# A change to a kernel

A Trainium2 kernel in Tile. Each change is traced through the code before it is run; then its result is given, and at the end why.

## The inputs

From the reference program:

~~~python
D_MODEL = 1024
BATCH = 1
SEQ = 128
DEPTH = 2
DEC_BATCH = 1
DEC_SEQ = 512
PAST_LEN = 128
GRID_W = 64
D_A = D_MODEL
HEAD_A = 64
H_A = D_A // HEAD_A
N_DIR = 2
W_LORA = 64
A_LORA = 64
G_LORA = 128
D_B = D_MODEL
CHUNK = 128
H_B = 8
HEAD_B = D_B // H_B
D_FF = 4 * D_MODEL
C_RWKV = 3 * D_A + N_DIR * (W_LORA + A_LORA) + G_LORA
D_IN = C_RWKV + 2 * D_B + 2 * D_MODEL
N_MOD = 6
EPS = 1e-6
GN_EPS = 64e-5
DECAY_SCALE = math.exp(-0.5)
kernel_name = 'hybrid_rwkv7_gmlp_diffusion_step'
_first_inputs = setup_inputs
_narrow_inputs = setup_inputs
~~~

The reference program's inputs, by name, type and shape:

~~~text
x_prompt: float32 [1, 128, 1024]
x_sample: float32 [1, 512, 1024]
state_rwkv: float32 [1, 2, 2, 16, 64, 64]
c: float32 [1, 1024]
c_ctx: float32 [1024]
w_ada: float32 [2, 1024, 6144]
b_ada: float32 [2, 6144]
norm1_g: float32 [2, 1024]
norm2_g: float32 [2, 1024]
w_in: float32 [2, 1024, 7552]
mu_shift: float32 [2, 3456]
w0: float32 [2, 2, 1024]
w_up: float32 [2, 2, 64, 1024]
a0: float32 [2, 2, 1024]
a_up: float32 [2, 2, 64, 1024]
g_up: float32 [2, 128, 1024]
k_k: float32 [2, 1024]
k_a: float32 [2, 1024]
r_k: float32 [2, 16, 64]
lnx_g: float32 [2, 1024]
lnx_b: float32 [2, 1024]
w_branch_a: float32 [2, 1024, 1024]
ln_v_g: float32 [2, 1024]
w_s: float32 [2, 8, 128, 128]
b_s: float32 [2, 8, 128]
w_branch_b: float32 [2, 1024, 1024]
w_out: float32 [2, 1024, 1024]
w1: float32 [2, 1024, 4096]
w2: float32 [2, 4096, 1024]
final_g: float32 [1024]
~~~

## The kernel

This version passes the check below. Parts that the changes do not touch are left out, as marked.

~~~python
import math
from contextlib import ExitStack
import concourse.bass as bass
from concourse import mybir
F32 = mybir.dt.float32
F32R = mybir.dt.float32r
AF = mybir.ActivationFunctionType
ALU = mybir.AluOpType
PSUM = bass.MemoryType.PSUM
DRAM = bass.MemoryType.DRAM
DM = 1024
TP = 128
TS = 512
T = TP + TS
HT = T // 2
NK = DM // 128
DEPTH = 2
NPAIR = 8
L = 64
NCH = T // L
DFF = 4 * DM
DS = math.exp(-0.5)
EPS = 1e-6
GN_EPS = 64e-5
KK_EPS = 1e-12
MU, W0, A0, KKC, KAC, RKC, LNG, LNB, LVG, N1G, N2G, BADA = 0, 27, 43, 59, 67, 75, 83, 91, 99, 107, 115, 123
NPAR = 171
# ... lines 28 to 34 stand in the diff
    nc = tc.nc
    ctx = ExitStack()
    with ctx:
        glob = ctx.enter_context(tc.tile_pool(name="glob", bufs=1))
        wpool = ctx.enter_context(tc.tile_pool(name="wpool", bufs=2))
        acts = ctx.enter_context(tc.tile_pool(name="acts", bufs=1))
        dram = ctx.enter_context(tc.tile_pool(name="dram", bufs=1, space=DRAM))
        psd = ctx.enter_context(tc.tile_pool(name="psd", bufs=2, space=PSUM))
        psr = ctx.enter_context(tc.tile_pool(name="psr", bufs=2, space=PSUM))
        def G(shape, name, dt=F32):
            return glob.tile(shape, dt, name=name, tag=name)
# ... lines 46 to 57 left out
        for half in range(2):
            s = slice(64 * half, 64 * half + 64)
# ... lines 60 to 63 left out
        cb = {}
# ... lines 65 to 69 left out
        def pv(t):
            return t.rearrange("p (x t) -> p x t", x=2)
# ... lines 72 to 79 left out
        def dense_ps():
            return psd.tile([128, 2, 512], F32, tag="d", name="dps")
        def load_w(src, eng=None, pool=wpool):
            raw = wpool.tile([128, 512], F32, tag="raw", name="raw", bufs=3)
            nc.sync.dma_start(raw, src)
            hi = pool.tile([128, 512], F32R, tag="hi", name="hi", bufs=2)
            nc.scalar.activation(hi, raw, AF.Copy)
            lo = pool.tile([128, 512], F32R, tag="lo", name="lo", bufs=2)
            (eng or nc.vector).tensor_tensor(lo, raw, hi.bitcast(F32), ALU.subtract)
            return hi, lo
# ... lines 90 to 97 left out
        def dense(src, xh, xl, nb=2, engs=(None, None)):
            ps = dense_ps()
            for kb in range(nb):
                wh, wl = load_w(src[:, kb * 512:(kb + 1) * 512], engs[kb % 2])
                mm_block(ps, wh, wl, xh, xl, 4 * kb, kb == 0, kb == nb - 1)
            return ps
        def f32mm(ps, lhsT, rhs, start=True, stop=True):
            for n in range(2):
                nc.tensor.matmul(ps[:, n, 0:HT], lhsT, rhs[:, n * HT:(n + 1) * HT], start=start, stop=stop)
        def split(hi, lo, x, eng=None):
            nc.scalar.activation(hi, x, AF.Copy)
            (eng or nc.vector).tensor_tensor(lo, x, hi.bitcast(F32), ALU.subtract)
        def new_acts():
            return (acts.tile([128, NK, T], F32R, tag="ah", name="ah"), acts.tile([128, NK, T], F32R, tag="al", name="al"))
# ... lines 112 to 114 left out
        def silu_c(scr):
            sc_bc = sc_cur[0] = scr.tile([128, 2, DM], F32, tag="sc", name="sc")
            for v in range(2):
                nc.sync.dma_start(sc_bc[:, v, :], I["cc"][v:v + 1, :].to_broadcast([128, DM]))
            th = scr.tile([128, DM], F32, tag="wjunk", name="silu")
            for v in range(2):
                nc.scalar.activation(th, sc_bc[:, v, :], AF.Tanh, scale=0.5)
                nc.vector.scalar_tensor_tensor(th, th, 1.0, sc_bc[:, v, :], ALU.add, ALU.mult)
                nc.vector.tensor_scalar(sc_bc[:, v, :], th, 0.5, None, ALU.mult)
# ... lines 124 to 126 left out
        def mod_setup(l):
            pars[l] = glob.tile([128, NPAR], F32, tag="par", name=f"par{l}")
            nc.sync.dma_start(pars[l], I["par"][l])
            dp = dpars[l] = G([128, DPAR], f"dpar{l}")
            p = pars[l]
            nc.vector.tensor_scalar(dp[:, 0:27], p[:, MU:MU + 27], -1.0, 1.0, ALU.mult, ALU.add)
            nc.vector.tensor_scalar(dp[:, 27:59], p[:, W0:W0 + 32], 0.5, None, ALU.mult)
# ... lines 134 to 141 stand in the diff
                nc.vector.tensor_tensor_reduce(junk, wt, sc_cur[0][:, v, :], 1.0, 0.0, ALU.mult, ALU.add, mods[l][:, j, v:v + 1])
        def mod_early(l):
            mod_bias(l, 0, 16)
            mod_gain(l, 0)
        def mod_late(l):
            m = mods[l]
            mod_bias(l, 16, 48)
            mod_gain(l, 1)
            nc.vector.tensor_scalar(m[:, 16:24], m[:, 16:24], 0.5, None, ALU.mult)
        def mod_bias(l, a, b):
            m = mods[l]
            nc.vector.tensor_tensor(m[:, a:b], m[:, a:b], pars[l][:, BADA + a:BADA + b].unsqueeze(2).to_broadcast([128, b - a, 2]), ALU.add)
        def mod_gain(l, part):
# ... lines 155 to 157 left out
            nc.vector.scalar_tensor_tensor(m[:, a + 8:a + 16], m[:, a + 8:a + 16], 1.0, gain.unsqueeze(2).to_broadcast([128, 8, 2]), ALU.add, ALU.mult)
        def hs(n):
            return slice(n * HT, (n + 1) * HT)
        def vpieces(n):
            return [(0, 0, TP), (1, TP, HT)] if n == 0 else [(1, HT, T)]
        def sumsq(x, k, acc, scr, halves=(0, 1)):
            w = slice(halves[0] * HT, (halves[-1] + 1) * HT)
# ... lines 165 to 170 left out
        class Rms:
# ... lines 172 to 178 left out
                ps = psr.tile([128, HT], F32, tag="pu", name="rps")
# ... lines 180 to 192 left out
            def norm(self, x, acc, l, part, n, hh, hl):
                rs = self.rstd(acc, n)
                m = mods[l]
                for k in range(NK):
                    t = self.scr.tile([128, T], F32, tag="nt", name="nt", bufs=3)
                    A = [m[:, 24 * part + 8 + k, v:v + 1] for v in range(2)]
                    B = [m[:, 24 * part + k, v:v + 1] for v in range(2)]
# ... lines 200 to 206 left out
                    else:
# ... lines 208 to 211 left out
                        nc.gpsimd.tensor_tensor(hl[:, k, w], t[:, w], hh[:, k, w].bitcast(F32), ALU.subtract)
        def dense_half(ps, src, xh, xl, n, nb=2):
            for kb in range(nb):
                wh, wl = load_w(src(kb))
                for k in range(4):
                    for j, (w, x) in enumerate(((wh, xh), (wh, xl), (wl, xh))):
                        nc.tensor.matmul(ps[:, n, 0:HT], w[:, k * 128:(k + 1) * 128], x[:, 4 * kb + k, hs(n)],
                                         start=(kb == 0 and k == 0 and j == 0), stop=(kb == nb - 1 and k == 3 and j == 2))
        def wsrc(w):
            return lambda kb: w[:, kb * 512:(kb + 1) * 512]
        def dense_pair(w0, w1, xh, xl, nb=2, after=None):
            pss = [dense_ps(), dense_ps()]
            for n in range(2):
                for ps, w in zip(pss, (w0, w1)):
                    dense_half(ps, w, xh, xl, n, nb)
                    if after:
                        after(ps, (w0, w1).index(w), n)
            return pss
        def residual(ps, x, l, gate, k, halves=(0, 1)):
            m = mods[l]
            for n in halves:
                for v, lo, hi in vpieces(n):
                    pp = ps[:, n, lo - n * HT:hi - n * HT]
                    nc.vector.scalar_tensor_tensor(x[:, k, lo:hi], pp, m[:, gate + k, v:v + 1], x[:, k, lo:hi], ALU.mult, ALU.add)
        xd = [dram.tile([128, NK, T], F32, name=f"xd{l}") for l in range(depth + 1)]
        bd = dram.tile([NK, 128, T], F32, name="bd")
# ... lines 238 to 243 stand in the diff
            raw = com.tile([128, T], F32, tag="f", name="zraw", bufs=3)
            if isinstance(ps, list):
                for n in range(2):
                    nc.scalar.activation(raw[:, hs(n)], ps[n][:, 0:HT], AF.Copy)
                    nc.scalar.activation(out[:, hs(n)], ps[n][:, 0:HT], AF.Identity, scale=dpars[l][:, col:col + 1])
            else:
                nc.scalar.activation(pv(raw), ps[:, :, 0:HT], AF.Copy)
                nc.scalar.activation(pv(out), ps[:, :, 0:HT], AF.Identity, scale=dpars[l][:, col:col + 1])
            z = cnt[0][cnt[1] % len(cnt[0])]
            cnt[1] += 1
            nc.sync.dma_start(z[0::2, 1:TP], raw[0::2, 0:TP - 1])
            nc.sync.dma_start(z[1::2, 0:TP - 1], raw[1::2, 1:TP])
            zg = z[:, TP:T].rearrange("p (r c) -> p r c", c=L)
            rg = raw[:, TP:T].rearrange("p (r c) -> p r c", c=L)
            nc.sync.dma_start(zg[0::4, :, 1:L], rg[0::4, :, 0:L - 1])
            nc.sync.dma_start(zg[1::4, :, 0:L - 1], rg[1::4, :, 1:L])
            nc.sync.dma_start(z[2::4, TP + L:T], raw[2::4, TP:T - L])
            nc.sync.dma_start(z[3::4, TP:T - L], raw[3::4, TP + L:T])
            nc.vector.scalar_tensor_tensor(out, z, pars[l][:, MU + col:MU + col + 1], out, ALU.mult, ALU.add)
        for l in range(depth):
            mark("n1")
            if l == 0:
                with tc.tile_pool(name="n1", bufs=1) as scr:
                    cT = scr.tile([128, NK, 2], F32, tag="cT", name="cT")
                    nc.sync.dma_start(cT, I["ccT"])
                    x = scr.tile([128, NK, T], F32, tag="x", name="x")
                    rms = Rms(scr)
                    nps = [psr.tile([128, 512], F32, tag="pu", name="nps") for _ in range(2)]
# ... lines 272 to 283 left out
                    hh, hl = new_acts()
# ... lines 285 to 287 left out
                    def z_weights(kb):
                        for b in range(3):
                            raw = scr.tile([128, 512], F32, tag="zr", name="zr", bufs=2)
                            nc.sync.dma_start(raw, I["win"][0, 24 + b][:, kb * 512:(kb + 1) * 512])
                            zw[b, kb] = [scr.tile([128, 512], F32R, tag=f"z{q}{b}{kb}", name=f"z{q}{b}{kb}") for q in range(2)]
                            split(*zw[b, kb], raw, nc.gpsimd)
                    zps = [dense_ps(), dense_ps()]
                    zps = [[t[:, n] for n in range(2)] for t in zps] + [[psr.tile([128, 512], F32, tag="pu", name="zps") for _ in range(2)]]
                    def mods_of(k):
                        wt = scr.tile([128, NK, 128], F32, tag="wadaT", name="wadaT", bufs=4)
# ... lines 298 to 306 left out
                    def norm_of(k):
                        t = scr.tile([128, T], F32, tag="nt", name="nt", bufs=3)
                        nc.gpsimd.tensor_tensor(t, x[:, k], rms.rs, ALU.mult)
                        for v, (a, b) in enumerate(((0, TP), (TP, T))):
                            nc.scalar.activation(t[:, a:b], t[:, a:b], AF.Identity, scale=mods[0][:, 8 + k, v:v + 1], bias=mods[0][:, k, v:v + 1])
                        split(hh[:, k], hl[:, k], t)
                    def z_of(k):
                        for b in range(3):
                            wh, wl = zw[b, k // 4]
                            c = slice((k % 4) * 128, (k % 4) * 128 + 128)
                            for j, (w, h) in enumerate(((wh, hh), (wh, hl), (wl, hh))):
                                for n in range(2):
                                    nc.tensor.matmul(zps[b][n][:, 0:HT], w[:, c], h[:, k, hs(n)], start=(k == 0 and j == 0), stop=(k == NK - 1 and j == 2))
# ... lines 320 to 328 left out
            P, DP = pars[l], dpars[l]
            with tc.tile_pool(name=f"com{l}", bufs=1) as com:
                zs_fix = []
                for n in range(1):
                    z = com.tile([128, T], F32, tag=f"zs{n}", name=f"zs{n}")
                    nc.gpsimd.memset(z, 0.0)
                    zs_fix.append(z)
# ... lines 336 to 461 stand in the diff
                    vp = []
                    for n in range(2):
                        z = rw.tile([128, T + 128], F32, tag=f"vp{n}", name=f"vp{n}")
                        nc.gpsimd.memset(z[:, 0:64], 0.0)
                        nc.gpsimd.memset(z[:, T + 64:T + 128], 0.0)
                        vp.append(z)
# ... lines 468 to 476 stand in the diff
                        t = fix(f"TT{i % 2}", [128, 20, L])
                        if new:
                            nc.gpsimd.memset(t[32:64, :, 0:32], 0.0)
                            nc.gpsimd.memset(t[96:128, :, 0:32], 0.0)
                        return t
                    st_ = {}
                    pre = tc.keep_in_program_order(nc.scalar.preload_act_table_set("natural_log_exp_and_others"))
                    def lnexp(*a, **k):
                        with tc.issue_after(pre.ins):
                            nc.scalar.activation(*a, **k)
                    def krv_block(i, which):
                        S = st_.setdefault(i, {})
                        if which == 2:
                            out = vp[0][:, 64:64 + T]
                        else:
                            S["kr"[which]] = out = rw.tile([128, T], F32, tag="kr"[which], name="kr"[which])
# ... lines 493 to 503 stand in the diff
                        out = []
                        for n in range(2):
                            pg = psr.tile([128, HT], F32, tag="pu", name="pg")
                            nc.tensor.matmul(pg, ones_b, x[:, n * HT:(n + 1) * HT], start=True, stop=True)
                            out.append((pg, slice(n * HT, (n + 1) * HT)))
                        return out
                    def front(i):
                        S = st_[i]
                        k, r, v = S["k"], S["r"], vp[0][:, 64:64 + T]
                        kcol = P[:, KKC + i:KKC + i + 1]
                        sq = tmp("kksq")
                        nc.scalar.activation(sq, k, AF.Square, scale=kcol)
                        for pg, n in gsum(sq):
                            lnexp(sq[:, n], pg, AF.Ln, bias=cb["e12"])
                        lnexp(sq, sq, AF.Exp, scale=-0.5)
                        kkn = tmp("kkn", "kkn", 1)
                        nc.vector.scalar_tensor_tensor(kkn, k, kcol, sq, ALU.mult, ALU.mult)
                        wc = S["wc"] = rw.tile([128, 2, NCH], F32, tag="wc", name="wc", bufs=2)
                        S["LA"], S["GR"], S["BK"] = {}, {}, {}
                        kd = {}
                        yield "kk"
# ... lines 525 to 647 left out
                    def back(i):
                        S = st_[i]
                        SV = fix("SV", [128, 20, 2, L])
# ... lines 651 to 671 left out
                        late = None
# ... lines 673 to 677 left out
                        def y_mm(pu, cs, us):
# ... lines 679 to 682 left out
                            for d in range(2):
                                tok = cs[d] if d == 0 else NCH - 1 - cs[d]
                                dst = y[:, tok * L:(tok + 1) * L]
                                if d:
                                    dst = dst[:, ::-1]
# ... lines 688 to 692 left out
                        for p in [2, 0, 3, 1] + list(range(4, 10)):
                            cs = [cidx(d, p) for d in range(2)]
                            us = [cs[0], NCH + cs[1]]
                            both = slice(us[0], us[1] + 1, us[1] - us[0])
                            pu = psr.tile([128, 2, 4, L], F32, tag="pu", name="pu")
# ... lines 698 to 715 left out
                            if p != 9:
# ... lines 717 to 719 left out
                                for h in range(2):
                                    s = slice(64 * h, 64 * h + 64)
                                    if p == 1:
                                        dst = sw[s]
                                    else:
                                        v0, v1 = cidx(0, p + 1), NCH + cidx(1, p + 1)
                                        dst = SV[s, v0:v1 + 1:v1 - v0, h, :]
# ... lines 727 to 731 left out
                            late = (pu, cs, us)
# ... lines 733 to 736 left out
                        bv = ftmp("bvl")
                        nc.sync.dma_start(bv, bvd[i])
                        yr, y = y, tmp("yc")
                        for pg, n in gsum(yr):
                            nc.vector.scalar_tensor_tensor(y[:, n], pg, -1.0 / 64, yr[:, n], ALU.mult, ALU.add)
                        sq = yr
                        nc.scalar.activation(sq, y, AF.Square)
                        for pg, n in gsum(sq):
                            lnexp(sq[:, n], pg, AF.Ln, scale=1.0 / 64, bias=cb["gn"])
                        lnexp(sq, sq, AF.Exp, scale=-0.5)
                        yield "gn"
                        nc.vector.tensor_tensor(y, y, sq, ALU.mult)
                        nc.vector.scalar_tensor_tensor(y, y, P[:, LNG + i:LNG + i + 1], bv, ALU.mult, ALU.add)
                        nc.vector.scalar_tensor_tensor(y, y, P[:, LNB + i:LNB + i + 1], gs, ALU.add, ALU.mult)
                        if i < NPAIR - 1:
                            nc.sync.dma_start(yd[i], y)
                        else:
                            split(ya[0][:, i], ya[1][:, i], y)
                        yield "gn"
                    def adv(g, what, i):
                        mark(f"{what}{i}:")
                        if SP[what] is None:
                            return next(g, None)
                        with tc.high_priority(offset=SP[what]):
                            return next(g, None)
# ... lines 762 to 768 stand in the diff
                            for w in ws:
                                mark("krv")
# ... lines 771 to 785 stand in the diff
                        for nm, n in (("LA0", 3), ("LA1", 3), ("BK0", 2), ("BK1", 2), ("GR0", 2), ("GR1", 2), ("TT0", 2)):
                            t = rw.tile(list(fixed[nm].shape), F32R, tag=nm, name=nm)
                            flat = t.rearrange("p a b c -> p (a b c)") if len(t.shape) == 4 else t.rearrange("p a b -> p (a b)")
                            sp += [flat[:, j * T:(j + 1) * T] for j in range(n)]
                        bh, bl = sp[0::2], sp[1::2]
# ... lines 791 to 841 stand in the diff
                        x = xpool.tile([128, NK, T], F32, tag="x", name="x")
                        acc = xpool.tile([128, T], F32, tag="nacc", name="nacc")
                        mb = p3.tile([128, NK, T], F32, tag="mb", name="mb")
                        mh = p3.tile([128, NK, T], F32R, tag="mh", name="mh")
                        ml = p3.tile([128, NK, T], F32R, tag="ml", name="ml")
                        for m in range(NK):
                            ps = dense(I["wba"][l, m], *ya)
                            g = ftmp("ga")
                            nc.sync.dma_start(g, gd[0, m])
                            nc.scalar.activation(g, g, AF.Tanh, scale=0.5)
                            nc.vector.scalar_tensor_tensor(pv(g), pv(g), 1.0, ps[:, :, 0:HT], ALU.add, ALU.mult)
                            yb = p3.tile([128, T], F32, tag="pt", name="yb", bufs=6)
                            nc.sync.dma_start(yb, ybd[m])
                            gb = p3.tile([128, T], F32, tag="pt", name="gb", bufs=6)
                            nc.sync.dma_start(gb, gd[1, m])
                            nc.scalar.activation(gb, gb, AF.Tanh, scale=0.5)
                            nc.vector.scalar_tensor_tensor(mb[:, m], gb, 1.0, yb, ALU.add, ALU.mult)
                            nc.vector.tensor_tensor(mb[:, m], mb[:, m], g, ALU.add)
                            split(mh[:, m], ml[:, m], mb[:, m])
                        for k in range(NK):
                            nc.sync.dma_start(x[:, k], I["xT"][:, k] if l == 0 else xd[l][:, k])
                        for m in range(NK - 2):
                            ps = dense(I["wo"][l, m], mh, ml)
                            residual(ps, x, l, 16, m)
                            sumsq(x, m, acc, p3)
                        hh, hl = new_acts()
# ... lines 868 to 875 left out
                    with tc.tile_pool(name=f"ff{l}", bufs=1) as ff:
# ... lines 877 to 879 left out
                        for half in range(2):
                            fh = ff.tile([128, 16, T], F32R, tag="fh", name="fh")
                            fl_ = ff.tile([128, 16, T], F32R, tag="fl", name="fl")
                            for m in range(16):
                                if half == 0 and m < 2:
                                    if m == 0:
                                        pss = dense_pair(wsrc(I["w1"][l, 0]), wsrc(I["w1"][l, 1]), hh, hl)
# ... lines 887 to 901 left out
                            for m in range(NK - 2 * half):
                                ps = dense_ps()
                                for kb in range(4):
                                    wh, wl = load_w(w2src(m)(kb))
# ... lines 906 to 913 left out
                        if not last:
                            hh, hl = new_acts()
# ... lines 916 to 930 left out
def prep(inp):
# ... lines 932 to 945 left out
    win = pack(g["w_in"])
    zv = g["w_in"][:, :, cr + 1024:cr + 2048].reshape(DEPTH, 2, 4, 128, 4, 256).transpose(0, 4, 1, 3, 2, 5).reshape(DEPTH, 8, 128, 1024)
    A["win"] = np.concatenate([win[:, 0:35], zv, win[:, 43:59]], 1)
    A["wba"], A["wbb"], A["wo"] = pack(g["w_branch_a"]), pack(g["w_branch_b"]), pack(g["w_out"])
    A["w1"], A["w2"] = pack(g["w1"]), pack(g["w2"])
    A["wada"] = g["w_ada"].transpose(0, 2, 1).reshape(DEPTH, 48, 128, DM)
    A["wadaT"] = pack(g["w_ada"][:, :, 0:16 * 128])[0]
    A["ccT"] = A["cc"].T.reshape(NK, 128, 2).transpose(1, 0, 2)
    A["lora"] = np.stack([g["w_up"].reshape(DEPTH, 128, DM), g["a_up"].reshape(DEPTH, 128, DM), g["g_up"]], 2)
    A["par"] = np.concatenate([cols(g[n]) for n in ("mu_shift", "w0", "a0", "k_k", "k_a", "r_k", "lnx_g", "lnx_b", "ln_v_g", "norm1_g", "norm2_g", "b_ada")], 2)
    A["fing"] = g["final_g"].reshape(NK, 128).T
    A["wsT"] = g["w_s"].transpose(0, 3, 1, 2)
    A["bs"] = g["b_s"]
    A["st"] = g["state_rwkv"][0].transpose(0, 2, 4, 1, 3).reshape(DEPTH, NPAIR, 128, 2, 64)
    return {k: np.ascontiguousarray(v) for k, v in A.items()}
_OUT = {"y": (128, NK, T), "st": (DEPTH, NPAIR, 128, 2, 64)}
def kernel(**inputs):
    import numpy as np
    import concourse.bacc as _bacc
# ... lines 965 to 971 stand in the diff
        emit(tc, I, O)
    r = _run(nc, [{"in_" + k: a for k, a in arrays.items()}], core_ids=[0]).results[0]
    y = r["out_y"].transpose(1, 0, 2).reshape(DM, T).T
    st = r["out_st"].reshape(DEPTH, NPAIR, 2, 64, 2, 64).transpose(0, 4, 1, 2, 5, 3).reshape(1, DEPTH, 2, 16, 64, 64)
    return (np.ascontiguousarray(y[:TP])[None], np.ascontiguousarray(y[TP:])[None], np.ascontiguousarray(st))
~~~

## The check

Each version is built for the chip and then run in the instruction-level simulator with its race detector on. The run must end, and the outputs must be finite and agree with the reference within bounds. A version can fail by a data race, a semaphore race, a deadlock, NaN or inf, wrong values, a read of memory that it has not written, or a refusal by the build. The simulator fills memory that was never written with NaN and refuses most reads of bytes that still belong to an earlier tile. Tile gives a tile its slot at its first write; tiles of one tag take their slots in the order in which the code first writes them, while other ready work may be reordered; a deadlock over slots is found when the kernel is built.

## Change 1, to the kernel above

~~~diff
--- before.py
+++ after.py
@@ -28,7 +28,7 @@
 DPAR = 27 + 16 + 16 + 8 + 8
 SPLIT = (((0, NCH),), ((0, NCH),))
 GORD = (((0, 4), (4, 4), (8, 2)), ((0, 4), (8, 2), (4, 4)))
-SP = {'n': (3, 2, 1, 2, 2, 1, 0, 0, 3, 1), 'v': 1, 'k': 4, 'r': 7, 'kk': 7, 'F': 200, 'B': None, 't': 10, 'g0': 2, 'gn': (2, 2, 2, 1, 2, 2, 2, 1)}
+SP = {'n': (3, 2, 1, 2, 2, 1, 0, 0, 3, 1), 'v': 1, 'k': 4, 'r': 7, 'kk': 7, 'F': 200, 'B': None, 't': 10, 'g0': 2, 'gn': (2, 3, 3, 3, 3, 3, 3, 2)}
 def cidx(d, p):
     return p if d == 0 else (p + 8) % 10
 def emit(tc, I, O, depth=DEPTH, mark=lambda s: None):
@@ -134,8 +134,8 @@
             nc.vector.tensor_scalar(dp[:, 59:67], p[:, KAC:KAC + 8], 0.5, None, ALU.mult)
             nc.vector.tensor_scalar(dp[:, 67:75], p[:, KAC:KAC + 8], -0.5, 1.0, ALU.mult, ALU.add)
             mods[l] = G([128, 48, 2], f"mod{l}")
-        def mod_col(l, j, scr):
-            wt = scr.tile([128, DM], F32, tag="wada", name="wada", bufs=2)
+        def mod_col(l, j, scr, bufs=2):
+            wt = scr.tile([128, DM], F32, tag="wada", name="wada", bufs=bufs)
             nc.sync.dma_start(wt, I["wada"][l, j])
             junk = scr.tile([128, DM], F32, tag="wjunk", name="wjunk")
             for v in range(2):
@@ -238,6 +238,7 @@
         ybd = dram.tile([NK, 128, T], F32, name="ybd")
         gd = dram.tile([2, NK, 128, T], F32, name="gd")
         yd = dram.tile([NK, 128, T], F32, name="yd")
+        zud = dram.tile([NK, 128, T], F32, name="zud")
         bvd = dram.tile([NPAIR, 128, T], F32, name="bvd")
         ld = dram.tile([5, NPAIR, 128, T], F32, name="ld")
         def shift_mix(ps, col, out, l, com, cnt):
@@ -336,126 +337,6 @@
                 cnt = [zs_fix, 0]
                 def ftmp(name):
                     return com.tile([128, T], F32, tag="f", name=name, bufs=3)
-                mark("p1")
-                with tc.tile_pool(name=f"p1_{l}", bufs=1) as p1:
-                    lah = p1.tile([128, 3, T], F32R, tag="lah", name="lah")
-                    lal = p1.tile([128, 3, T], F32R, tag="lal", name="lal")
-                    late = iter(range(16, 48 if l == 0 else 16))
-                    if l == 0:
-                        silu_c(p1)
-                    def mod_some(n):
-                        for _, j in zip(range(n), late):
-                            mod_col(0, j, p1)
-                    for j in range(3):
-                        mod_some(0)
-                        if l == 0:
-                            ps = zps[j]
-                        elif j < 2:
-                            if j == 0:
-                                pss = dense_pair(wsrc(I["win"][l, 24]), wsrc(I["win"][l, 25]), hh, hl)
-                            ps = pss[j]
-                        else:
-                            ps = dense(I["win"][l, 24 + j], hh, hl)
-                        t = p1.tile([128, T], F32, tag="pt", name="lz", bufs=4)
-                        shift_mix(ps, 24 + j, t, l, com, cnt)
-                        if j == 0:
-                            nc.scalar.activation(t, t, AF.Tanh)
-                        elif j == 2:
-                            nc.scalar.activation(t, t, AF.Tanh, scale=0.5)
-                            nc.vector.tensor_scalar(t, t, 0.5, 0.5, ALU.mult, ALU.add)
-                        split(lah[:, j], lal[:, j], t)
-                    stat = p1.tile([128, 5, 4], F32, tag="stat", name="stat")
-                    vts = [p1.tile([128, DM], F32, tag=f"v{tk}", name=f"v{tk}") for tk in range(5)]
-                    uts = p1.tile([128, NK, T], F32, tag="u", name="u")
-                    bs_bc = p1.tile([128, NK, 128], F32, tag="bsb", name="bsb")
-                    nc.sync.dma_start(bs_bc, I["bs"][l:l + 1].to_broadcast([128, NK, 128]))
-                    wst = p1.tile([128, NK, 128], F32, tag="wst", name="wst")
-                    nc.sync.dma_start(wst, I["wsT"][l])
-                    turn = [0]
-                    def halves_ps():
-                        turn[0] += 1
-                        if turn[0] % 2:
-                            t = dense_ps()
-                            return [t[:, n] for n in range(2)]
-                        tag = ("g", "pu")[turn[0] // 2 % 2]
-                        return [psr.tile([128, 512], F32, tag=tag, name="hps") for _ in range(2)]
-                    def spatial(h):
-                        ps = halves_ps()
-                        for tk in range(5):
-                            o = ps[tk // 4][:, (tk % 4) * 128:(tk % 4) * 128 + 128]
-                            nc.tensor.matmul(o, vts[tk][:, h * 128:(h + 1) * 128], wst[:, h, :], start=True, stop=True)
-                        st = p1.tile([128, T], F32, tag="st", name="st", bufs=3)
-                        bsv = bs_bc[:, h, :].unsqueeze(1)
-                        nc.vector.scalar_tensor_tensor(st[:, 0:512].rearrange("p (a t) -> p a t", a=4), ps[0].rearrange("p (a t) -> p a t", a=4),
-                                                       P[:, LVG + h:LVG + h + 1], bsv.to_broadcast([128, 4, 128]), ALU.mult, ALU.add)
-                        nc.vector.scalar_tensor_tensor(st[:, 512:640], ps[1][:, 0:128], P[:, LVG + h:LVG + h + 1], bs_bc[:, h, :], ALU.mult, ALU.add)
-                        nc.vector.tensor_tensor(st, st, uts[:, h], ALU.mult)
-                        nc.sync.dma_start(bd[h], st)
-                    def lora_units():
-                        for j in range(3):
-                            for hf in range(2):
-                                wh, wl = load_w(I["lora"][l, :, j, hf * 512:(hf + 1) * 512], pool=p1)
-                                for i in range(4 * hf, 4 * hf + 4):
-                                    cs = slice((i % 4) * 128, (i % 4) * 128 + 128)
-                                    for d in range(2 if j < 2 else 1):
-                                        s = slice(64 * d, 64 * d + 64) if j < 2 else slice(0, 128)
-                                        ps = halves_ps()
-                                        for jj, (w, x) in enumerate(((wh, lah), (wh, lal), (wl, lah))):
-                                            for n in range(2):
-                                                nc.tensor.matmul(ps[n][:, 0:HT], w[s, cs], x[s, j, n * HT:(n + 1) * HT], start=(jj == 0), stop=(jj == 2))
-                                        t = p1.tile([128, T], F32, tag="pt", name="up", bufs=4)
-                                        col = 27 + 16 * j + d * 8 + i
-                                        for n in range(2):
-                                            if j < 2:
-                                                nc.scalar.activation(t[:, hs(n)], ps[n][:, 0:HT], AF.Tanh, scale=0.5, bias=DP[:, col:col + 1])
-                                            else:
-                                                nc.scalar.activation(t[:, hs(n)], ps[n][:, 0:HT], AF.Copy)
-                                        nc.sync.dma_start(ld[2 * j + d, i], t)
-                                        yield
-                    units = lora_units()
-                    def lora(n):
-                        for _ in range(n):
-                            if next(units, 0) == 0:
-                                break
-                    for q in range(4):
-                        mod_some(0)
-                        pss = [dense_ps(), dense_ps()]
-                        for kb in range(4):
-                            wh, wl = load_w(I["win"][l, 35 + 2 * q + kb // 2, :, (kb % 2) * 512:(kb % 2) * 512 + 512])
-                            for kk in range(2):
-                                k = 2 * kb + kk
-                                for tk in range(5):
-                                    o = pss[tk // 4][:, (tk % 4) // 2, (tk % 2) * 256:(tk % 2) * 256 + 256]
-                                    for j, (w, x) in enumerate(((wh, hh), (wl, hh), (wh, hl))):
-                                        nc.tensor.matmul(o, x[:, k, tk * 128:(tk + 1) * 128], w[:, kk * 256:(kk + 1) * 256],
-                                                         start=(k == 0 and j == 0 and tk % 2 == 0), stop=(k == 7 and j == 2 and (tk % 2 == 1 or tk == 4)))
-                        for tk in range(5):
-                            o = pss[tk // 4][:, (tk % 4) // 2, (tk % 2) * 256:(tk % 2) * 256 + 256]
-                            nc.scalar.activation(vts[tk][:, q * 256:(q + 1) * 256], o, AF.Gelu_apprx_tanh)
-                        lora(2)
-                    for tk in range(5):
-                        bst = p1.tile([128, 2, 6], F32, tag="bst", name="bst", bufs=2)
-                        for n in range(2):
-                            nc.vector.bn_stats(bst[:, n, :], vts[tk][:, n * 512:(n + 1) * 512])
-                        nc.vector.bn_aggr(stat[:, tk, 0:2], bst)
-                    for m in range(8):
-                        mod_some(4)
-                        ps = dense(I["win"][l, 27 + m], hh, hl)
-                        nc.scalar.activation(pv(uts[:, m]), ps[:, :, 0:HT], AF.Gelu_apprx_tanh)
-                        if m == 0:
-                            nc.scalar.activation(stat[:, :, 2], stat[:, :, 1], AF.Ln, bias=cb["e6"])
-                            nc.scalar.activation(stat[:, :, 3], stat[:, :, 2], AF.Exp, scale=-0.5)
-                            for tk in range(5):
-                                nc.vector.tensor_scalar(vts[tk], vts[tk], stat[:, tk, 0:1], stat[:, tk, 3:4], ALU.subtract, ALU.mult)
-                        lora(4)
-                        if m >= 2:
-                            spatial(m - 2)
-                    if l == 0:
-                        mod_late(0)
-                    for h in range(NK - 2, NK):
-                        lora(1)
-                        spatial(h)
-                    lora(40)
                 with tc.tile_pool(name=f"rw{l}", bufs=1) as rw:
                     def tmp(name, tag="t", bufs=2):
                         return rw.tile([128, T], F32, tag=tag, name=name, bufs=bufs)
@@ -468,9 +349,11 @@
                     E = rw.tile([128, NCH, L + 1], F32, tag="E", name="E")
                     nc.gpsimd.memset(E[:, :, 0:1], 1.0)
                     fixed = {}
+                    odd = [None]
                     def fix(name, shape):
                         if name not in fixed:
-                            fixed[name] = rw.tile(shape, F32, tag=name, name=name)
+                            pool = odd[0] if name in ("LA2", "LA3", "BK2", "BK3", "GR2", "GR3", "TT1") else rw
+                            fixed[name] = pool.tile(shape, F32, tag=name, name=name)
                         return fixed[name]
                     def get_tt(i):
                         new = f"TT{i % 2}" not in fixed
@@ -493,11 +376,11 @@
                         blk = (8, 0, 16)[which] + i
                         ps = dense(I["win"][l, blk], hh, hl, engs=(None, nc.gpsimd))
                         shift_mix(ps, blk, out, l, com, cnt)
-                    def gate_block(x, m):
-                        ps = dense(I["win"][l, 43 + 8 * x + m], hh, hl, engs=(None, nc.gpsimd))
+                    def spill_block(blk, dst):
+                        ps = dense(I["win"][l, blk], hh, hl, engs=(None, nc.gpsimd))
                         t = ftmp("spill")
                         nc.scalar.activation(pv(t), ps[:, :, 0:HT], AF.Copy)
-                        nc.sync.dma_start(gd[x, m], t)
+                        nc.sync.dma_start(dst, t)
                     def ch(t):
                         return t.rearrange("p (c t) -> p c t", t=L)
                     def gsum(x):
@@ -762,7 +645,7 @@
                     def drain(g, what, i):
                         while adv(g, what, i) is not None:
                             pass
-                    gates = [(x, m) for x in range(2) for m in range(8)]
+                    fillers = [(27 + m, zud[m]) for m in range(8)] + [(43 + 8 * x + m, gd[x, m]) for x in range(2) for m in range(8)]
                     gi = 0
                     def krv(i, *ws):
                         if i < NPAIR:
@@ -771,15 +654,121 @@
                                 krv_block(i, w)
                     def gate(n):
                         nonlocal gi
-                        for _ in range(min(n, len(gates) - gi)):
+                        for _ in range(min(n, len(fillers) - gi)):
                             mark("gate")
-                            gate_block(*gates[gi])
+                            spill_block(*fillers[gi])
                             gi += 1
                     def run(i, n=99):
                         f = fronts.get(i)
                         for _ in range(n):
                             if f is None or adv(f, "F", i) is None:
                                 break
+                    fronts = {i: front(i) for i in range(NPAIR)}
+                    ya = None
+                    mark("p1")
+                    with tc.tile_pool(name=f"p1_{l}", bufs=1) as p1:
+                        lah = p1.tile([128, 3, T], F32R, tag="lah", name="lah")
+                        lal = p1.tile([128, 3, T], F32R, tag="lal", name="lal")
+                        for j in range(3):
+                            if l == 0:
+                                ps = zps[j]
+                            elif j < 2:
+                                if j == 0:
+                                    pss = dense_pair(wsrc(I["win"][l, 24]), wsrc(I["win"][l, 25]), hh, hl)
+                                ps = pss[j]
+                            else:
+                                ps = dense(I["win"][l, 24 + j], hh, hl)
+                            t = p1.tile([128, T], F32, tag="pt", name="lz", bufs=3)
+                            shift_mix(ps, 24 + j, t, l, com, cnt)
+                            if j == 0:
+                                nc.scalar.activation(t, t, AF.Tanh)
+                            elif j == 2:
+                                nc.scalar.activation(t, t, AF.Tanh, scale=0.5)
+                                nc.vector.tensor_scalar(t, t, 0.5, 0.5, ALU.mult, ALU.add)
+                            split(lah[:, j], lal[:, j], t)
+                        krv(0, 0, 1, 2)
+                        stat = p1.tile([128, 5, 4], F32, tag="stat", name="stat")
+                        vts = [p1.tile([128, DM], F32, tag=f"v{tk}", name=f"v{tk}") for tk in range(5)]
+                        turn = [0]
+                        def halves_ps():
+                            turn[0] += 1
+                            if turn[0] % 2:
+                                t = dense_ps()
+                                return [t[:, n] for n in range(2)]
+                            tag = ("g", "pu")[turn[0] // 2 % 2]
+                            return [psr.tile([128, 512], F32, tag=tag, name="hps") for _ in range(2)]
+                        def spatial(h):
+                            ws = p1.tile([128, 128], F32, tag="wst", name="wst", bufs=2)
+                            nc.sync.dma_start(ws, I["wsT"][l, :, h])
+                            bs = p1.tile([128, 128], F32, tag="bsb", name="bsb", bufs=2)
+                            nc.sync.dma_start(bs, I["bs"][l:l + 1, h].to_broadcast([128, 128]))
+                            ps = halves_ps()
+                            for tk in range(5):
+                                o = ps[tk // 4][:, (tk % 4) * 128:(tk % 4) * 128 + 128]
+                                nc.tensor.matmul(o, vts[tk][:, h * 128:(h + 1) * 128], ws, start=True, stop=True)
+                            st = p1.tile([128, T], F32, tag="st", name="st", bufs=2)
+                            nc.vector.scalar_tensor_tensor(st[:, 0:512].rearrange("p (a t) -> p a t", a=4), ps[0].rearrange("p (a t) -> p a t", a=4),
+                                                           P[:, LVG + h:LVG + h + 1], bs.unsqueeze(1).to_broadcast([128, 4, 128]), ALU.mult, ALU.add)
+                            nc.vector.scalar_tensor_tensor(st[:, 512:640], ps[1][:, 0:128], P[:, LVG + h:LVG + h + 1], bs, ALU.mult, ALU.add)
+                            nc.sync.dma_start(bd[h], st)
+                        def lora_units():
+                            for hf in range(2):
+                                for j in range(3):
+                                    wh, wl = load_w(I["lora"][l, :, j, hf * 512:(hf + 1) * 512])
+                                    for i in range(4 * hf, 4 * hf + 4):
+                                        cs = slice((i % 4) * 128, (i % 4) * 128 + 128)
+                                        for d in range(2 if j < 2 else 1):
+                                            s = slice(64 * d, 64 * d + 64) if j < 2 else slice(0, 128)
+                                            ps = halves_ps()
+                                            for jj, (w, x) in enumerate(((wh, lah), (wh, lal), (wl, lah))):
+                                                for n in range(2):
+                                                    nc.tensor.matmul(ps[n][:, 0:HT], w[s, cs], x[s, j, n * HT:(n + 1) * HT], start=(jj == 0), stop=(jj == 2))
+                                            t = p1.tile([128, T], F32, tag="pt", name="up", bufs=3)
+                                            col = 27 + 16 * j + d * 8 + i
+                                            for n in range(2):
+                                                if j < 2:
+                                                    nc.scalar.activation(t[:, hs(n)], ps[n][:, 0:HT], AF.Tanh, scale=0.5, bias=DP[:, col:col + 1])
+                                                else:
+                                                    nc.scalar.activation(t[:, hs(n)], ps[n][:, 0:HT], AF.Copy)
+                                            nc.sync.dma_start(ld[2 * j + d, i], t)
+                                            yield
+                        units = lora_units()
+                        def lora(n):
+                            for _ in range(n):
+                                if next(units, 0) == 0:
+                                    break
+                        lora(20)
+                        run(0, 5)
+                        for q in range(4):
+                            pss = [dense_ps(), dense_ps()]
+                            for kb in range(4):
+                                wh, wl = load_w(I["win"][l, 35 + 2 * q + kb // 2, :, (kb % 2) * 512:(kb % 2) * 512 + 512])
+                                for kk in range(2):
+                                    k = 2 * kb + kk
+                                    for tk in range(5):
+                                        o = pss[tk // 4][:, (tk % 4) // 2, (tk % 2) * 256:(tk % 2) * 256 + 256]
+                                        for j, (w, x) in enumerate(((wh, hh), (wl, hh), (wh, hl))):
+                                            nc.tensor.matmul(o, x[:, k, tk * 128:(tk + 1) * 128], w[:, kk * 256:(kk + 1) * 256],
+                                                             start=(k == 0 and j == 0 and tk % 2 == 0), stop=(k == 7 and j == 2 and (tk % 2 == 1 or tk == 4)))
+                            for tk in range(5):
+                                o = pss[tk // 4][:, (tk % 4) // 2, (tk % 2) * 256:(tk % 2) * 256 + 256]
+                                nc.scalar.activation(vts[tk][:, q * 256:(q + 1) * 256], o, AF.Gelu_apprx_tanh)
+                            lora(5)
+                            run(0, 3)
+                        for tk in range(5):
+                            bst = p1.tile([128, 2, 6], F32, tag="bst", name="bst", bufs=2)
+                            for n in range(2):
+                                nc.vector.bn_stats(bst[:, n, :], vts[tk][:, n * 512:(n + 1) * 512])
+                            nc.vector.bn_aggr(stat[:, tk, 0:2], bst)
+                        lnexp(stat[:, :, 2], stat[:, :, 1], AF.Ln, bias=cb["e6"])
+                        lnexp(stat[:, :, 3], stat[:, :, 2], AF.Exp, scale=-0.5)
+                        for tk in range(5):
+                            nc.vector.tensor_scalar(vts[tk], vts[tk], stat[:, tk, 0:1], stat[:, tk, 3:4], ALU.subtract, ALU.mult)
+                        krv(1, 0, 1)
+                        for h in range(NK):
+                            run(0, 2)
+                            spatial(h)
+                        run(0)
                     def branch_b():
                         mark("bb")
                         sp = []
@@ -791,51 +780,61 @@
                         for m in range(NK):
                             t = tmp("bs", "ta", 2)
                             nc.sync.dma_start(t, bd[m])
+                            u = ftmp("u")
+                            nc.sync.dma_start(u, zud[m])
+                            nc.scalar.activation(u, u, AF.Gelu_apprx_tanh)
+                            nc.vector.tensor_tensor(t, t, u, ALU.mult)
                             split(bh[m], bl[m], t)
                         for m in range(NK):
                             ps = dense(I["wbb"][l, m], bh, bl)
                             t = tmp("yb", "kr"[m % 2], 1)
                             nc.scalar.activation(pv(t), ps[:, :, 0:HT], AF.Copy)
                             nc.sync.dma_start(ybd[m], t)
-                    fronts = {i: front(i) for i in range(NPAIR)}
-                    ya = None
-                    krv(0, 0, 1, 2)
-                    run(0, SP["t"])
-                    gate(SP["g0"])
-                    run(0)
-                    b = back(0)
-                    adv(b, "B", 0)
-                    krv(1, 0, 1)
-                    run(1, 5)
-                    for i in range(NPAIR):
-                        ng = SP["gn"][i]
-                        for step in range(10):
-                            adv(b, "B", i)
-                            run(i + 1, SP["n"][step])
-                            if step == SP["v"]:
-                                krv(i + 1, 2)
-                            if step == SP["k"]:
-                                krv(i + 2, 0)
-                            if step == SP["r"]:
-                                krv(i + 2, 1)
-                            if step == SP["kk"]:
-                                run(i + 2, 1)
-                        gate(min(ng, 1))
-                        if i == NPAIR - 1:
-                            ya = new_acts()
-                            for j in range(NPAIR - 1):
-                                t = ftmp("ya")
-                                nc.sync.dma_start(t, yd[j])
-                                split(ya[0][:, j], ya[1][:, j], t)
-                        drain(b, "B", i)
-                        if i == NPAIR - 1:
-                            branch_b()
-                        gate(ng - 1)
-                        run(i + 1)
-                        if i + 1 < NPAIR:
-                            b = back(i + 1)
-                            adv(b, "B", i + 1)
-                        run(i + 2, 4)
+                    with tc.tile_pool(name=f"rwb{l}", bufs=1) as rwb:
+                        odd[0] = rwb
+                        late = iter(range(16, 48 if l == 0 else 16))
+                        if l == 0:
+                            silu_c(rwb)
+                        def mod_some(n):
+                            for _, j in zip(range(n), late):
+                                mod_col(0, j, rwb, 1)
+                        b = back(0)
+                        adv(b, "B", 0)
+                        gate(SP["g0"])
+                        run(1, 5)
+                        for i in range(NPAIR):
+                            ng = SP["gn"][i]
+                            for step in range(10):
+                                adv(b, "B", i)
+                                run(i + 1, SP["n"][step])
+                                if step % 2:
+                                    mod_some(1)
+                                if step == SP["v"]:
+                                    krv(i + 1, 2)
+                                if step == SP["k"]:
+                                    krv(i + 2, 0)
+                                if step == SP["r"]:
+                                    krv(i + 2, 1)
+                                if step == SP["kk"]:
+                                    run(i + 2, 1)
+                            gate(ng if i == NPAIR - 1 else min(ng, 1))
+                            if i == NPAIR - 1:
+                                if l == 0:
+                                    mod_late(0)
+                                ya = new_acts()
+                                for j in range(NPAIR - 1):
+                                    t = ftmp("ya")
+                                    nc.sync.dma_start(t, yd[j])
+                                    split(ya[0][:, j], ya[1][:, j], t)
+                            drain(b, "B", i)
+                            if i == NPAIR - 1:
+                                branch_b()
+                            gate(ng - 1)
+                            run(i + 1)
+                            if i + 1 < NPAIR:
+                                b = back(i + 1)
+                                adv(b, "B", i + 1)
+                            run(i + 2, 4)
                 mark("p3")
                 with tc.tile_pool(name=f"x{l}", bufs=1) as xpool:
                     with tc.tile_pool(name=f"p3_{l}", bufs=1) as p3:
@@ -965,7 +964,7 @@
     import concourse.tile as _tile
     from concourse.bass_utils import run_bass_kernel_spmd as _run
     arrays = prep(inputs)
-    nc = _bacc.Bacc("TRN2", target_bir_lowering=False, num_devices=1)
+    nc = _bacc.Bacc("TRN2", target_bir_lowering=False, num_devices=1, dynamic_dma_scratch_size=2048)
     I = {k: nc.dram_tensor("in_" + k, a.shape, mybir.dt.from_np(a.dtype), kind="ExternalInput").ap() for k, a in arrays.items()}
     O = {k: nc.dram_tensor("out_" + k, s, F32, kind="ExternalOutput").ap() for k, s in _OUT.items()}
     with _tile.TileContext(nc) as tc:
~~~

### Trace

1. Hunks in order.
 - `SP['gn']` becomes (2,3,3,3,3,3,3,2).
 - `mod_col` gains `bufs`, for tag `wada`.
 - DRAM tile `zud` is new.
 - The `p1` block leaves its place before `rw`.
 - `fix` sends LA2, LA3, BK2, BK3, GR2, GR3 and TT1 to the pool in `odd[0]`.
 - `gate_block` becomes `spill_block(blk, dst)`, and `gates` becomes `fillers` with 24 entries.
 - `p1` returns inside `rw`, interleaved with `krv(0..)`, `run(0,..)` and `krv(1,0,1)`. `load_w` for the lora weights now uses `wpool`, and `spatial` loads `ws` and `bs` per head.
 - `branch_b` loads `zud`, applies Gelu and multiplies.
 - Pool `rwb` holds the odd tiles and `sc`, `wada`, `wjunk`.
 - `mod_some` and `mod_late` move into the pair loop.
 - `dynamic_dma_scratch_size=2048` is set.

2. Filler count. `gate(SP["g0"])` issues 2. Pairs 0 to 6 issue 2+3·6 = 20 through `gate(min(ng,1))` and `gate(ng-1)`, giving 22. Pair 7 calls `gate(ng if i == NPAIR - 1 ...)` = 2, giving 24. The later `gate(1)` finds min(1, 0) = 0. All `hh`/`hl` readers therefore precede `ya = new_acts()` in code, so the single `ah`/`al` slot can be released. The `zud` entries are fillers 0 to 7, issued by pair 1 or 2, long before `branch_b` reads them. Blocks 27+m are the old u blocks.

3. Modulation columns. `if step % 2: mod_some(1)` gives five per pair. 32 columns end in pair 6 at step 3 (30 + 2). `mod_late(0)` runs in pair 7 before p3 reads columns 16 and up. `silu_c(rwb)` sets `sc_cur[0]` before the first `mod_col`. `th` and `junk` share `wjunk` at the same shape, with `th` dead first. `wada` with one buffer only serializes.

4. Does front(0) read `ld` before it is written? `lora_units` now loops hf outside. For hf=0: j=0 gives 8 units, j=1 gives 8, j=2 gives 4, so `lora(20)` writes `ld[0..4, 0..3]`. Only then does `run(0, 5)` start. Four `lora(5)` calls write the other 20, for i = 4 to 7. The total is 40, and pairs 4 to 7 come far later.

5. Does `krv(1, 0, 1)` take the one-slot `k` and `r` tags while front(0) still needs them? Before it, front(0) has advanced 5 + 4·3 = 17 yields. In the passing loop, `krv(i+2, 0)` comes after 5+3+2+1+2+2 = 15 yields of front(i+1), and `krv(i+2, 1)` after 16. Fronts are the same generator, so k is done by 15 and r by 16; 17 covers both. `run(0)` finishes front(0) before `run(1, 5)`, so `kkn` with one slot is also safe. `vp[0]` is rewritten by `krv(1, 2)` at step 1 as before.

6. Is an odd name made while `odd[0]` is None? In `p1` only front(0) runs. The printed name rule is `f"TT{i % 2}"`, and `branch_b` treats LA0, LA1 and the like as the even set that pair 7 leaves free. Front(1) first runs after `odd[0] = rwb`. The lines inside front are left out, but the even set fits pair 0. `branch_b` only retags even names, all in `rw`. A tag first used in an outer pool while an inner one is open already occurs: `com`'s `f` was first used inside `p1`.

7. Lora weights held across the q loop: can this deadlock? After q=0, `lora(5)` emits units 21 to 25. Their `wh`, `wl` (call it A, j=0, units 21 to 28) stay needed for units 26 to 28 after q=1. During q=1 four `load_w` calls use the same `wpool` tags with `bufs=2`: kb0 takes the other slot, and kb1 needs one too. If slots went round strictly, kb1 would wait for A. A waits for unit 27, whose odd turn takes `dense_ps()`. That waits for q=1's two `pss`, which wait for kb1: a cycle.

8. The rule that decides step 7 is that slots come from a free pool at the first write. kb0's slot is freed once its 30 matmuls (2 kk × 5 tk × 3) end, and kb1 can take it while A stays put. kb2 and kb3 follow through the same slot. Then `pss` is evacuated by Gelu, units 26 to 28 get their banks, and A is freed. After q=1 the second load (j=1, units 29 to 36) is held across q=2 (units 31 to 35 follow) and q=3 (unit 36). Never more than one lora weight is live when a q loop starts, so one slot remains. `raw` with three buffers is read only by the split. The effect is lost double buffering, not a cycle.

9. PSUM in `p1`. `halves_ps` takes a `d` tile on odd turns and two `g` or `pu` tiles on even turns, read at once by ScalarE or VectorE. For layer 0, `zps[2]` holds two `pu` slots until the third `shift_mix`, before `krv(0,...)` and before any front. `gsum` takes two `pu` tiles and its callers drain both without a yield between. Whether front holds a `g` or `pu` tile across a yield is in left-out lines; a reader of such a tile would not by itself wait for later `hps` tiles.

10. `spatial`. `wsT` is (layer, s, head, t), so `I["wsT"][l, :, h]` is [128,128]. `I["bs"][l:l+1, h]` is [1,128], broadcast to [128,128]; `bs.unsqueeze(1).to_broadcast([128, 4, 128])` matches the four token blocks. Each VectorE instruction has one PSUM tensor input, within the PSUM rule of the Trainium skill. The product with u moves to `branch_b`: `bd` holds the spatial result, `u` is Gelu of the spilled block, and `t*u` is split. Algebra is unchanged. `bd` is written for all heads in `p1` before that.

11. Activation tables. Gelu, Tanh and Ln/Exp now mix more on ScalarE. The ScalarE page of the Trainium skill says a missing function gives a wrong result silently, but also that a compiler pass puts a load before every activation that needs one. `pre` is defined before the new `p1`, so `lnexp` for `stat` resolves. `stat` column 1 is written by `bn_aggr` first.

12. Space. Growth in the pair loop over the earlier `rw` is `sc` 8192 + `wada` 4096 + `wjunk` 4096 = 16384 bytes. If `p1` holds: `lah`/`lal` 15360, `pt` 7680, `v` 20480, `st` 5120, `wst` and `bsb` 2048, about 50.9 KB. `rwb`: LA2/LA3 at least 15360, BK 10240, GR 10240, TT1 5120, plus 16384, about 57.3 KB. So `rwb` is the peak. The scratch falls from 16 KiB to 2048 bytes, which gives 14336, so 2048 more must have been free. Visible tags sum to about 200 KB against 227328 bytes before `glob` and the unseen `rw` tags; the exact total cannot be formed.

13. The smaller scratch: the SBUF and DMA pages of the Trainium skill tie it to descriptor rings of GPSIMD-issued DMAs. Every printed DMA is `nc.sync`, which the skill describes as hardware-generated and without that ring, so nothing printed needs the room.

14. Weighing. Data order through `ld`, `bd`, `zud` and `gd` closes by program order on tracked tiles. The riskiest access is the lora `wh`/`wl` held across the q loop; it closes with slots taken from the free pool, because `lora(5)` leaves one lora weight live and one slot of two. Residual doubts are a deadlock over slots if unseen front lines hold PSUM, and the space total. No certain fault follows, so the forecast is a pass.

Verdict before the run: it passes the check (chance of passing: 69 in 100).

### Result

The version passed the check.

## Why change 1 passed

A near version deadlocked:

~~~text
DeadlockException: Deadlock detected!
Tile par1_13337 (needed by I-13338, InstDMACopy from kernel.py::129) is waiting for a slot of tag 'par' of pool 'glob' (bufs=1); all of that tag's slots are held by par0_164.
Tile bs_11420 (needed by I-11421, InstDMACopy from kernel.py::782) is waiting for a slot of tag 'ta' of pool 'rw0' (bufs=2); all of that tag's slots are held by bs_11404, bs_11412.
Tile hi_11535 (needed by I-11536, InstActivation from kernel.py::86) is waiting for a slot of tag 'hi' (without tag= or offset=, a tile's tag is its name) of pool 'wpool' (bufs=2); all of that tag's slots are held by hi_11471, hi_11501.
[cut]
~~~

From that version to this one:

~~~diff
--- before.py
+++ after.py
@@ -818,5 +818,5 @@
                                 if step == SP["kk"]:
                                     run(i + 2, 1)
-                            gate(min(ng, 1))
+                            gate(ng if i == NPAIR - 1 else min(ng, 1))
                             if i == NPAIR - 1:
                                 if l == 0:
~~~

The easiest place to break was the hand-over of the one-slot `ah`/`al` tags at `ya = new_acts()`. Every `spill_block` reads the old `hh`, `hl`, so writing each before that point is the safe order. `gate(ng if i == NPAIR - 1 else min(ng, 1))` ensures it: 2 + 20 + 2 = 24 fillers, and the later `gate(ng - 1)` finds none.

With `gate(min(ng, 1))`, pair 7 issues only filler 23 there; the 24th follows `branch_b()`. The rest of the chain is likely, since the message is cut. The `split(ya...)` writes wait for the old activations, whose last reader is that 24th filler. Its `hi` waits in code order behind those of `branch_b`, where `hi_11535`, by its number still one of `branch_b`'s own, finds both slots held by `hi_11471` and `hi_11501`. Those matmuls need `bh`, `bl`, which need `u = ftmp("u")`. The seven `ftmp("ya")` loads come first on the three `f` slots and cannot drain, so `bs_11404` and `bs_11412` keep `ta` and `bs_11420` waits. `par1_13337` is probably a later victim behind `par0_164`.

The rule, first writes of one tag in code order, is the stated Tile rule; the message shows the held slots.

On a chip. No chip run of this version is shown, and a pass in the simulator leaves that open.

The trace in hindsight. The forecast was right. Step 2 decided it: its count of 24 recounts, and it concludes that all `hh`/`hl` readers precede `ya = new_acts()`, the very order the near version lost. It did not follow the cycle a left-over filler would close through `f`, `bh` and `hi`. 

Step 14 ranked the lora weights held across the q loop as riskiest; step 8 closes that correctly, with one live lora weight and one free slot of two. Steps 5, 6 and 9 rested partly on left-out lines of `front`, and step 12 had no full total. The pass settles, for the build and simulator, the slot-deadlock and space doubts.

To carry over. When deferred work that reads a one-slot tile is redistributed over a loop, count that every reader is issued before the tag's next tile is first written. If one remains, follow its other tags for slots held by work waiting on that new tile.
